# A change to a kernel

A Trainium2 kernel in Tile. Each change is traced through the code before it is run; then its result is given, and at the end why.

## The inputs

From the reference program:

~~~python
D_MODEL = 1024
BATCH = 1
SEQ = 1024
DEPTH = 1
DEC_BATCH = 8
DEC_SEQ = 4
PAST_LEN = 1024
PAGE_SIZE = 128
CHUNK = 128
A_GROUPS = 4
A_GROUP_DIM = 128
A_WIDTH = A_GROUPS * A_GROUP_DIM
HEAD_DIM = 64
KV_HEADS = 4
DIL_PAIRS = ((128, 1), (512, 4), (2048, 16))
N_DIL = len(DIL_PAIRS)
Q_HEADS = N_DIL * KV_HEADS
Q_W = Q_HEADS * HEAD_DIM
KV_W = KV_HEADS * HEAD_DIM
BAND = 128
MAX_WINDOW = 2048
C_WIDTH = 512
CONV_W = 3
D_FF = -(-(8 * D_MODEL) // (3 * 256)) * 256
EPS = 1e-6
SPLIT_SIZES = (A_WIDTH, A_WIDTH, Q_W, KV_W, KV_W, C_WIDTH, C_WIDTH, C_WIDTH, D_MODEL, D_MODEL, D_MODEL)
SPLIT_IDX = tuple(sum(SPLIT_SIZES[:i + 1]) for i in range(len(SPLIT_SIZES) - 1))
IN_W = sum(SPLIT_SIZES)
kernel_name = 'hybrid_gated_gmlp_dilated_conv_decoder_step'
_drawn_inputs = setup_inputs
def setup_inputs(seed: int = 0) -> dict:
    key = jax.random.key(seed)
    ks = jax.random.split(key, 24)
    f32 = jnp.float32
    def nrm(i, shape, scale):
        return jax.random.normal(ks[i], shape, f32) * scale
    win = min(MAX_WINDOW, PAST_LEN)
    return {
        'x_prompt': nrm(0, (BATCH, SEQ, D_MODEL), 1.0),
        'x_sample': nrm(1, (DEC_BATCH, DEC_SEQ, D_MODEL), 1.0),
        'cache_k_win': nrm(2, (DEPTH, DEC_BATCH, win, KV_HEADS, HEAD_DIM), 1.0),
        'cache_v_win': nrm(3, (DEPTH, DEC_BATCH, win, KV_HEADS, HEAD_DIM), 1.0),
        'state_conv': nrm(4, (DEPTH, DEC_BATCH, CONV_W - 1, C_WIDTH), 1.0),
        'g_pre_mix': 1.0 + nrm(5, (DEPTH, D_MODEL), 0.02),
        'g_post_mix': 1.0 + nrm(6, (DEPTH, D_MODEL), 0.02),
        'g_pre_ffn': 1.0 + nrm(7, (DEPTH, D_MODEL), 0.02),
        'g_post_ffn': 1.0 + nrm(8, (DEPTH, D_MODEL), 0.02),
        'w_in': nrm(9, (DEPTH, D_MODEL, IN_W), D_MODEL ** -0.5),
        'a_ln_g': 1.0 + nrm(10, (DEPTH, A_WIDTH), 0.02),
        'a_ln_b': nrm(11, (DEPTH, A_WIDTH), 0.02),
        'a_ws': nrm(12, (DEPTH, A_GROUPS, CHUNK, CHUNK), CHUNK ** -0.5),
        'a_bs': 1.0 + nrm(13, (DEPTH, A_GROUPS, CHUNK), 0.02),
        'c_conv_w': nrm(14, (DEPTH, CONV_W, C_WIDTH), CONV_W ** -0.5),
        'c_conv_b': nrm(15, (DEPTH, C_WIDTH), 0.02),
        'w_br_a': nrm(16, (DEPTH, A_WIDTH, D_MODEL), A_WIDTH ** -0.5),
        'w_br_b': nrm(17, (DEPTH, KV_W, D_MODEL), KV_W ** -0.5),
        'w_br_c': nrm(18, (DEPTH, C_WIDTH, D_MODEL), C_WIDTH ** -0.5),
        'b_gate': nrm(19, (DEPTH, 3 * D_MODEL), 0.02),
        'w_o': nrm(20, (DEPTH, D_MODEL, D_MODEL), D_MODEL ** -0.5),
        'w_ff_gate': nrm(21, (DEPTH, D_MODEL, D_FF), D_MODEL ** -0.5),
        'w_ff_up': nrm(22, (DEPTH, D_MODEL, D_FF), D_MODEL ** -0.5),
        'w_ff_down': nrm(23, (DEPTH, D_FF, D_MODEL), D_FF ** -0.5),
    }
def setup_inputs(seed=0):
    import zlib
    import numpy as np
    out = dict(_drawn_inputs(seed))
    spreads = {}
    factors = {'g_post_mix': 3.324,
     'g_pre_ffn': 3.443,
     'g_post_ffn': 56.138,
     'a_ln_g': 19.941,
     'a_ln_b': 20.26,
     'a_bs': 6.192,
     'c_conv_b': 4.378,
     'b_gate': 8.0}
    for name, (base, spread) in spreads.items():
        noise = np.random.default_rng([zlib.crc32(name.encode()), seed]).standard_normal(out[name].shape)
        drawn = base * np.exp(spread * noise) if base else spread * noise
        out[name] = jnp.asarray(drawn.astype(out[name].dtype))
    for name, factor in factors.items():
        out[name] = (out[name] * factor).astype(out[name].dtype)
    return out
~~~

## The kernel

This version passes the check below. Parts that the changes do not touch are left out, as marked.

~~~python
from contextlib import ExitStack, nullcontext
from itertools import chain
import concourse.bass as bass
import concourse.tile as tile
from concourse import mybir
from concourse._compat import with_exitstack
F32 = mybir.dt.float32
F32R = mybir.dt.float32r
AF = mybir.ActivationFunctionType
ALU = mybir.AluOpType
AX = mybir.AxisListType
P = 128
D = 1024
KD = D // P
TP = 1024
TS = 32
T = TP + TS
NB = 3
BW = T // NB
PB = (BW, BW, TP - 2 * BW)
LW = BW
QW = T // 4
QP = 288
H = 64
NKV = 4
AW = 512
FF = 2816
NF = FF // P
DIL = (1, 4, 16)
EPS = 1e-6
NEG = -1.0e30
REFETCH = 4
NKS = 672
SLOPES = [[2.0 ** (-8.0 * (g * NKV + h + 1) / 12.0) * DIL[g] for h in range(NKV)] for g in range(3)]
U_K, U_UA, U_Q, U_C, U_G = 0, 2, 6, 12, 24
U_BA, U_BC, U_BB = 48, 52, 56
U_O, U_FF = 58, 66
N_UNITS = U_FF + 2 * NF
NP = NF // 2
NC = (NP + 1) // 2
def _unit_order():
    n = [(u, False) for u in range(U_G)]
    n[U_UA + 1] = (U_UA + 1, True)
    n += [(u, False) for u in (U_G, U_G + 1, )]
    n += [(U_BA, False), (U_BB, False), (U_BA + 1, False), (U_BA + 2, False), (U_BB + 1, False), (U_BA + 3, False)]
    n += [(u, False) for u in range(U_BC, U_BC + 4)]
    n += [(U_O + f, f >= REFETCH) for f in range(KD)]
    n += [(U_O + f, False) for f in range(REFETCH)] * 3
    return n
@with_exitstack
def tile_decoder_step(ctx: ExitStack, tc: tile.TileContext, i, o):
    nc = tc.nc
    SB, PS = bass.MemoryType.SB, bass.MemoryType.PSUM
    cp = ctx.enter_context(tc.tile_pool(name="cp", bufs=1))
    up = ctx.enter_context(tc.tile_pool(name="up", bufs=32))
    wp = ctx.enter_context(tc.tile_pool(name="wp", bufs=3))
    sp = ctx.enter_context(tc.tile_pool(name="sp", bufs=2))
    front = ExitStack()
    vp = front.enter_context(tc.tile_pool(name="vp", bufs=3))
    banked = ExitStack()
    pp = banked.enter_context(tc.tile_pool(name="pp", bufs=2, space=PS))
    dp = ctx.enter_context(tc.tile_pool(name="dp", bufs=1, space=bass.MemoryType.DRAM))
    serial = [0]
    def nm(s):
        serial[0] += 1
        return f"{s}_{serial[0]}"
    def U(dt=F32, w=T):
        return up.tile([P, w], dt, tag="U", name=nm("U"))
    def V(dt=F32):
        return vp.tile([P, T], dt, tag="V", name=nm("V"))
    banks = {"mm": 2, "s": 4, "t": 1, "o": 1}
    turn = [0]
    def psum(tag=None):
        if tag is None:
            turn[0] += 1
            tag = ("mm", "s", "s")[turn[0] % 3]
        return pp.tile([P, 512], F32, tag=tag, name=nm(tag), bufs=banks[tag])
    def norm_bank():
        return psum("t")
    def const(name, shape, src=None, dt=F32):
        t = cp.tile(shape, dt, tag=name, name=name)
        if src is not None:
            fill(t, src)
        return t
    def small(shape, tag, bufs=2, dt=F32):
        return sp.tile(shape, dt, tag=tag, name=nm(tag), bufs=bufs)
    def tmp(tag="ta"):
        return small([P, 2 * QW], tag, 3)
    def claim(*tiles):
        for t in tiles:
            nc.gpsimd.memset(t[:, :1].bitcast(F32), 0.0)
    def split(x, hi, lo, eng=None):
        nc.scalar.copy(hi, x)
        (eng or nc.vector).tensor_tensor(out=lo, in0=x, in1=hi.bitcast(F32), op=ALU.subtract)
    as_written = [False]
    def matmul(*a, **k):
        ins = nc.tensor.matmul(*a, **k)
        return tc.keep_in_program_order(ins) if as_written[0] else ins
    def mm3(out, w, x, start, stop, onto=False):
        matmul(out, w[0], x[0], start=start, stop=False, skip_group_check=onto)
        matmul(out, w[0], x[1], start=False, stop=False, skip_group_check=onto)
        matmul(out, w[1], x[0], start=False, stop=stop, skip_group_check=onto)
    order = _unit_order()
    ready, fetched, pace = [], [0], [None]
    def load(n):
        raw = wp.tile([P, 1024], F32, tag="wr", name=nm("wr"), bufs=3)
        pace[0] = nc.sync.dma_start(out=raw, in_=i["w"][n])
        return raw
    def fill(out, in_):
        with tc.issue_after(pace[0].ins):
            nc.sync.dma_start(out=out, in_=in_)
    def fetch(n, spare=False, raw=None):
        raw = raw or load(n)
        if spare:
            kept = U_O <= n < U_O + REFETCH + 2
            hi, lo = (V(F32R) if kept else U(F32R))[:, :1024], (V(F32R) if n == U_O + REFETCH else U(F32R))[:, :1024]
        else:
            hi = wp.tile([P, 1024], F32R, tag="wh", name=nm("wh"), bufs=3)
            lo = wp.tile([P, 1024], F32R, tag="wl", name=nm("wl"), bufs=3)
        split(raw, hi, lo)
        return hi, lo
    def ahead(n):
        while len(ready) < n and fetched[0] < len(order):
            m, spare = order[fetched[0]]
            ready.append((m, fetch(m, spare)))
            fetched[0] += 1
    def unit(n, more=1):
        ahead(1 + more)
        m, halves = ready.pop(0)
        assert m == n, (m, n)
        return halves
    def bs(b):
        return slice(b * BW, (b + 1) * BW)
# ... lines 134 to 137 left out
    last = nc.scalar.activation(small([P, 12], "r4")[:, :4], ones[:, :4], AF.Square)
    def rstd(*sums, out=None, soon=True):
        w = sums[0].shape[-1]
        n = w // 32
        ps = norm_bank()
        with tc.high_priority() if soon else nullcontext():
            for q, s in enumerate(sums):
                matmul(ps[:, :w], ones, s, start=q == 0, stop=q == len(sums) - 1)
        t = tmp("tb")[:, :w]
        nc.vector.transpose(t, ps[:, :w])
        r = small([P, 12], "r4")[:, :n]
# ... lines 149 to 158 left out
    G_PM, G_QM, G_PF, G_QF, V_BG, V_CW, V_CB = 0, 8, 16, 24, 32, 56, 68
    def vec(off):
        return vecs[:, off : off + 1]
    h_hi = [U(F32R) for _ in range(KD)]
    h_lo = [U(F32R) for _ in range(KD)]
    def load_blk(src, parts=1, ts=None):
        ts = ts or [U() for _ in range(3)]
        for q in range(3):
            n = min(3, KD - 3 * q)
            step = n if parts == 1 else 1
            for c in range(0, n, step):
                nc.sync.dma_start(
                    out=ts[q][:, c * BW : (c + step) * BW], in_=src[:, 3 * q + c : 3 * q + c + step, :]
                )
        return ts
    def blk(ts, k):
        return ts[k // 3][:, (k % 3) * BW : (k % 3 + 1) * BW]
    def first_sums(xt):
        sums = []
        for q in range(2):
            ssum = small([P, LW], "ssum", 3)[:, :BW]
            for k in range(4 * q, 4 * q + 4):
                sq = ssum if k % 4 == 0 else tmp()[:, :BW]
                nc.scalar.activation(sq, blk(xt, k), AF.Square)
                if k % 4:
                    nc.vector.tensor_add(ssum, ssum, sq)
            sums.append(ssum)
        return sums
    def proj(w, b, ps):
        for k in range(KD):
            c = slice(k * P, (k + 1) * P)
            mm3(
                ps[:, :BW],
                (w[0][:, c], w[1][:, c]),
                (h_hi[k][:, bs(b)], h_lo[k][:, bs(b)]),
                k == 0,
                k == KD - 1,
            )
# ... lines 197 to 199 left out
    after = [last.ins]
    def then(f, *args):
        with tc.issue_after(after[0]):
            return f(*args)
    def scale_in(xt, k0, k1):
        for k in range(k0, k1):
            x, hi, lo = blk(xt, k), h_hi[k][:, bs(0)], h_lo[k][:, bs(0)]
            with tc.issue_after(after[0]):
                last = nc.scalar.activation(hi, x, AF.Copy, scale=vec(G_PM + k))
            after[0] = last.ins
            nc.vector.scalar_tensor_tensor(
                out=lo, in0=x, scalar=vec(G_PM + k), in1=hi.bitcast(F32), op0=ALU.mult, op1=ALU.subtract
            )
    def rows_norm(b, xt):
        rstd(*then(first_sums, xt), out=rb[:, bs(b)], soon=False)
    h_dram = dp.tile([P, KD, T], F32, tag="h_dram", name="h_dram")
    def normed(b, xt):
        for k in range(KD):
            x = blk(xt, k)
            nc.vector.scalar_tensor_tensor(
                out=x, in0=x, scalar=vec(G_PM + k), in1=rb[:, bs(b)], op0=ALU.mult, op1=ALU.mult
            )
            split(x, h_hi[k][:, bs(b)], h_lo[k][:, bs(b)])
# ... lines 223 to 230 left out
    raw = [wp.tile([P, 1024], F32, tag="wr", name=nm("wr"), bufs=3)]
# ... lines 232 to 237 left out
    w4 = [[wp.tile([P, 1024], F32R, tag=t, name=nm(t), bufs=3) for t in ("wh", "wl")]]
# ... lines 239 to 247 left out
    for b in range(NB):
        pss = [psum() for _ in range(4)]
        for f in range(2):
            proj(w4[f], b, pss[f])
# ... lines 252 to 258 left out
        for f in range(4):
            dst, ps = (kT[f] if f < 2 else uT[f - 2])[:, bs(b)], pss[f][:, :BW]
            if b == 0:
                nc.vector.tensor_tensor(out=dst, in0=ps, in1=rb[:, bs(0)], op=ALU.mult)
                ps = dst
            elif f < 2:
# ... lines 265 to 270 left out
    HV = (AW + 256) // 2
    def wv_half(c):
        wv = []
        for k2 in range(KD // 2):
            raw = wp.tile([P, 1024], F32, tag="wr", name=nm("wr"), bufs=3)
            nc.sync.dma_start(out=raw[:, : 2 * HV], in_=i["wv"][c, k2])
            hi, lo = U(F32R), U(F32R)
            split(raw[:, : 2 * HV], hi[:, : 2 * HV], lo[:, : 2 * HV])
            for q in range(2):
                wv.append((hi[:, q * HV : (q + 1) * HV], lo[:, q * HV : (q + 1) * HV]))
        return wv
    hs = wp.tile([P, 1024], F32R, tag="wh", name=nm("wh"), bufs=3)
# ... lines 283 to 289 left out
    v_dram = dp.tile([TP, 256], F32, tag="v_dram", name="v_dram")
    v_smp = const("v_smp", [TS, 256])
    gv = [U(F32, 1024) for _ in range(5)]
    def gvt(n):
        return gv[n // 2][:, (n % 2) * AW : (n % 2 + 1) * AW]
    mv = const("mv", [P, 9, 2])
    nc.vector.memset(mv, 1.0)
    def va_stats(n, rows):
        st = small([P, 6], "bst")
        nc.vector.bn_stats(out=st[:rows], in_=gvt(n)[:rows])
        nc.vector.bn_aggr(out=mv[:rows, n, :], in_=st[:rows])
# ... lines 301 to 356 left out
        fill=0.0,
# ... lines 358 to 365 left out
        fill=0.0,
# ... lines 367 to 389 left out
    outs = dp.tile([10, P, T], F32, tag="outs", name="outs")
# ... lines 391 to 404 left out
        ps = psum("s")
# ... lines 406 to 415 left out
    st_dram = dp.tile([TP, 3, 8], F32, tag="st_dram", name="st_dram")
    oT = [[None, None] for _ in range(3)]
    def regroup(dst, ps, g, b):
        d, n0, n = DIL[g], b * BW, PB[b]
        nc.vector.tensor_scalar(
            out=dst[:, :TP].rearrange("p (c a) -> p c a", c=d)[:, :, n0 // d : (n0 + n) // d],
            in0=ps[:, :n].rearrange("p (a c) -> p c a", c=d),
            scalar1=H ** -0.5,
            scalar2=None,
            op0=ALU.mult,
        )
# ... lines 427 to 446 left out
    for g in range(3):
# ... lines 448 to 475 left out
        for hp in range(2):
# ... lines 477 to 503 left out
            for n in range(8):
# ... lines 505 to 508 left out
                if n % 2 == 0:
                    pss = [psum("s"), psum("s")]
                pt = tmp()[:, :512].rearrange("p (h k) -> p h k", h=2)
                nmax = small([P, 2], "nmax", 4)
                for h in range(2):
                    hs_ = slice(h * 64, (h + 1) * 64)
                    ps = pss[h][:, (n % 2) * 256 : (n % 2) * 256 + nk * P]
                    nc.tensor.matmul(
                        ps,
                        qT[hs_, n * P : (n + 1) * P],
                        kg[hp][hs_, k0 : k0 + nk * P],
                        start=True,
                        stop=True,
                    )
                    nc.vector.tensor_tensor_reduce(
# ... lines 524 to 527 left out
                        scalar=-3.0e38,
                        op0=ALU.add,
                        op1=ALU.max,
                        accum_out=stg[:, n, hp * 2 + h : hp * 2 + h + 1],
                    )
                nc.vector.tensor_scalar(
                    out=nmax, in0=stg[:, n, hp * 2 : hp * 2 + 2], scalar1=-1.0, scalar2=None, op0=ALU.mult
                )
                for h in range(2):
# ... lines 537 to 543 left out
                    )
                tp = psum("t")
                for h in range(2):
                    for c in range(nk):
                        at = (h * nk + c) * P
                        last = nc.tensor.transpose(tp[:, at : at + P], pt[:, h, c * P : (c + 1) * P], ident)
                pT = tmp("tb")
                nc.vector.tensor_copy(pT[:, : 2 * nk * P], tp[:, : 2 * nk * P])
                late.append((n, nk, pT))
                if n % 2 and n > 1:
                    with tc.issue_after(last.ins):
                        for _ in range(2):
# ... lines 556 to 574 left out
    def sample_set(se):
        hp, bg = se // 2, se % 2
        msk = U()
        fill(msk[:, :NKS], i["maskS"][se])
        kv = [U() for _ in range(5)]
        for q in range(5):
            fill(kv[q][:, :1024], i["kv"][hp, bg, q])
        if se == 0:
            fill(hmask, i["hmask"])
        for _ in range(3):
            yield
        pa, pb = psum("s"), psum("s")
        rows = [slice(32 * j, 32 * j + 32) for j in range(4)]
        qb = [qs[:, hp, bg * 4 + j, :] for j in range(4)]
        for j, r in enumerate(rows):
            nc.tensor.matmul(
                pa[r, :512], qb[j], kv[j // 2][:, (j % 2) * 512 : (j % 2 + 1) * 512], start=True, stop=True
            )
        for j, r in enumerate(rows):
            nc.tensor.matmul(pb[r, :P], qb[j], kv[2][:, j * P : (j + 1) * P], start=True, stop=True)
        for j, r in enumerate(rows):
            nc.tensor.matmul(pb[r, P : P + TS], qb[j], kS[:, hp, :], start=True, stop=True)
        s = msk
        m0 = small([P, 1], "m0")
        m = stS[:, 0, se : se + 1]
        nc.vector.tensor_tensor_reduce(
            out=s[:, :512], in0=pa, in1=msk[:, :512], scale=1.0, scalar=-3.0e38,
            op0=ALU.add, op1=ALU.max, accum_out=m0,
        )
        nc.vector.tensor_tensor_reduce(
            out=s[:, 512:NKS], in0=pb[:, :160], in1=msk[:, 512:NKS], scale=1.0, scalar=m0,
            op0=ALU.add, op1=ALU.max, accum_out=m,
        )
        nm_ = small([P, 1], "nms")
        nc.vector.tensor_scalar(out=nm_, in0=m, scalar1=-1.0, scalar2=None, op0=ALU.mult)
        nc.scalar.activation(
            s[:, :NKS], s[:, :NKS], AF.Exp, bias=nm_, accum_out=stS[:, 1, se : se + 1]
        )
        yield
        pT = U()
        tp = psum("t")
        for c in range(4):
            nc.tensor.transpose(tp[:, c * P : (c + 1) * P], s[:, c * P : (c + 1) * P], ident)
        nc.vector.tensor_copy(pT[:, :512], tp)
        tp = psum("t")
        nc.tensor.transpose(tp[:, :P], s[:, 512:640], ident)
        nc.tensor.transpose(tp[:TS, P : 2 * P], s[:, 640:NKS], ident)
        nc.vector.tensor_copy(pT[:, 512:640], tp[:, :P])
        nc.vector.tensor_copy(pT[:TS, 640:768], tp[:TS, P : 2 * P])
        yield
        po = psum("o")
        for c in range(5):
            for j, r in enumerate(rows):
                m = j * 5 + c + 4
                vc = kv[2 + m // 8][:, (m % 8) * P : (m % 8 + 1) * P]
                nc.tensor.matmul(
                    po[r, :P], pT[:, c * P + 32 * j : c * P + 32 * j + 32], vc,
                    start=c == 0, stop=False,
                )
        for j, r in enumerate(rows):
            nc.tensor.matmul(
                po[r, :P], pT[:TS, 640 + 32 * j : 640 + 32 * j + 32], v_smp[:, hp * P : (hp + 1) * P],
                start=False, stop=True,
            )
        nc.scalar.copy(oS[:, se, :], po[:, :P])
        yield
    def branch_in(o0, nk, xs):
        ts = [U() for _ in range(nk)]
        for k, t in enumerate(ts):
            fill(t, outs[o0 + k])
        for t in ts:
            yield
            xs.append((U(F32R), U(F32R)))
            split(t, *xs[-1])
    def mix_groups():
# ... lines 650 to 666 left out
        for g in range(3):
            dst = den if g == 0 else dtmp
            nc.vector.tensor_tensor(out=dst, in0=rw[:, :, g * 4 : g * 4 + 4], in1=dn[g], op=ALU.mult)
            if g:
                nc.vector.tensor_add(den, den, dtmp)
        nc.vector.reciprocal(den, den)
        for g in range(3):
            s = rw[:, :, g * 4 : g * 4 + 4]
            nc.vector.tensor_tensor(out=s, in0=s, in1=den, op=ALU.mult)
        yield
        yield
        rT = U(F32R, TP)[:12], U(F32R, TP)[:12]
        for half in range(2):
            tp = psum("t")
            for n in range(4):
                nc.tensor.transpose(tp[:12, n * P : (n + 1) * P], rw[:, half * 4 + n, :], ident)
# ... lines 683 to 686 left out
        for hp in range(2):
            for g in range(3):
                for half in range(2):
                    ps = psum("s")
                    for q in range(2):
                        nc.tensor.matmul(
# ... lines 693 to 703 left out
                    if g == 0:
                        nc.vector.tensor_tensor(out=dst, in0=ps, in1=oT[0][hp][:, half * 512 : (half + 1) * 512], op=ALU.mult)
                    else:
                        t5 = tmp("tb")[:, :512]
                        nc.vector.tensor_tensor(
                            out=t5.rearrange("p (a c) -> p a c", c=d), in0=psv, in1=src, op=ALU.mult
                        )
                        nc.vector.tensor_add(dst, dst, t5)
                yield
            nc.scalar.dma_start(out=outs[4 + hp][:, :TP], in_=ob[hp][:, :TP])
    def sample_sum():
        tp = psum("t")
        nc.tensor.transpose(tp[:4, :P], stS[:, 0, :], ident)
        nc.tensor.transpose(tp[:4, P : 2 * P], stS[:, 1, :], ident)
        sT = tmp()[:4, : 2 * P]
        nc.vector.tensor_copy(sT, tp[:4, : 2 * P])
        mv4 = sT[:, :P].rearrange("p (j g x) -> p j g x", j=4, x=8)
# ... lines 721 to 724 left out
        nc.vector.tensor_tensor(out=mxs, in0=mxs, in1=mv4[:, :, 2, :], op=ALU.max)
        ws = tmp()[:4, :P]
        nc.vector.memset(ws, 0.0)
        wv4 = ws.rearrange("p (j g x) -> p j g x", j=4, x=8)
        for g in range(3):
            nc.vector.tensor_tensor(out=wv4[:, :, g, :], in0=mv4[:, :, g, :], in1=mxs, op=ALU.subtract)
        nc.scalar.activation(ws, ws, AF.Exp)
        dsum = small([4, 4, 8], "dsum", 1)
        dt2 = small([4, 4, 8], "dt2", 1)
        for g in range(3):
            dst = dsum if g == 0 else dt2
            nc.vector.tensor_tensor(out=dst, in0=wv4[:, :, g, :], in1=dv4[:, :, g, :], op=ALU.mult)
            if g:
                nc.vector.tensor_add(dsum, dsum, dt2)
        nc.vector.reciprocal(dsum, dsum)
        for g in range(3):
            nc.vector.tensor_tensor(out=wv4[:, :, g, :], in0=wv4[:, :, g, :], in1=dsum, op=ALU.mult)
        yield
        tp = psum("t")
        nc.tensor.transpose(tp[:, :4], ws, ident[:4, :4])
        rS = small([P, 4], "rS", 1)
        nc.vector.tensor_copy(rS, tp[:, :4])
        for hp in range(2):
            yield
            ps = psum("t")
            for bg in range(2):
                se = hp * 2 + bg
                nc.vector.scalar_tensor_tensor(
                    out=oS[:, se, :], in0=oS[:, se, :], scalar=rS[:, se : se + 1], in1=hmask, op0=ALU.mult, op1=ALU.mult
                )
                nc.tensor.matmul(ps[:, bg * 16 : bg * 16 + 16], oS[:, se, :], selS, start=True, stop=True)
            obs = small([P, TS], "obs")
            nc.scalar.copy(obs, ps[:, :TS])
            nc.scalar.dma_start(out=outs[4 + hp][:, TP:], in_=obs)
    cst = const("cst", [P, 4, 8, 2], i["cst"])
    convo = const("convo", [P, 4, 18])
    def conv(f, z, yb):
        zs = small([P, 8, 6], "zs")
        nc.vector.tensor_copy(zs[:, :, 0:2], cst[:, f])
        nc.vector.tensor_copy(zs[:, :, 2:6], z[:, TP:].rearrange("p (b t) -> p b t", t=4))
        nc.vector.tensor_copy(convo[:, f, 0:2], z[:, TP - 2 : TP])
        nc.vector.tensor_copy(convo[:, f, 2:18].rearrange("p (b t) -> p b t", t=2), zs[:, :, 4:6])
        yield
        y = V()
        cw = [vec(V_CW + 3 * f + t) for t in range(3)]
        cb_ = vec(V_CB + f)
        nc.vector.tensor_scalar(
            out=y[:, :TP], in0=z[:, :TP], scalar1=cw[2], scalar2=cb_, op0=ALU.mult, op1=ALU.add
        )
        ys = y[:, TP:].rearrange("p (b t) -> p b t", t=4)
        nc.vector.tensor_scalar(
            out=ys, in0=zs[:, :, 2:6], scalar1=cw[2], scalar2=cb_, op0=ALU.mult, op1=ALU.add
        )
        for s in (1, 2):
            nc.vector.scalar_tensor_tensor(
                out=y[:, s:TP], in0=z[:, : TP - s], scalar=cw[2 - s], in1=y[:, s:TP], op0=ALU.mult, op1=ALU.add
            )
            nc.vector.scalar_tensor_tensor(
                out=ys, in0=zs[:, :, 2 - s : 6 - s], scalar=cw[2 - s], in1=ys, op0=ALU.mult, op1=ALU.add
            )
            yield
        nc.vector.tensor_mul(y, y, yb)
        nc.scalar.dma_start(out=outs[6 + f], in_=y)
        if f == 3:
            nc.scalar.dma_start(out=o["conv"], in_=convo)
        yield
    attn = chain(mix_groups(), *(sample_set(se) for se in range(4)), sample_sum())
    taps = iter(())
    def tick():
        next(taps, None)
        next(attn, None)
    sets = [[None] * 8, [None] * 8]
    def qs_(q):
        return slice(q * QW, (q + 1) * QW)
    def put(n, x, s):
        hi, lo = U(F32R), U(F32R)
        split(x, hi, lo)
        sets[s][n] = [(hi[:, qs_(k)], lo[:, qs_(k)]) for k in range(4)]
    def halves(s, b11, b21, b12, b22):
        def sub(out, a, b):
            nc.vector.tensor_tensor(out=out, in0=a, in1=b, op=ALU.subtract)
        sub(b12, b12, b11)
        sub(b22, b22, b12)
        yield
        sub(b11, b22, b11)
        sub(b21, b21, b22)
        put(2, b22, s)
        yield
        put(3, b11, s)
        put(4, b12, s)
        yield
        put(5, b21, s)
        yield
    turns, wx = {"wr": 0, "wh": 0, "wl": 0}, None
    def ring(tag, dt=F32R):
        turns[tag] += wx is not None
        if turns[tag] % 4 == 1:
            return wx.tile([P, 1024], dt, tag=tag + "x", name=nm(tag), bufs=1)
        return wp.tile([P, 1024], dt, tag=tag, name=nm(tag), bufs=3)
    def pair():
        return pf.tile([P, 1024], F32, tag="pair", name=nm("pair"), bufs=4)
    def raw_unit(n):
        t = ring("wr", F32)
        pace[0] = nc.sync.dma_start(out=t, in_=i["w"][n])
        return t
    def halved(n0, n1, spare):
        r0, r1 = raw_unit(n0), raw_unit(n1)
        a, b = slice(0, 512), slice(512, 1024)
        out = {}
        def parts(n, x, tiles, c):
            hi, lo = tiles[0][:, c], tiles[1][:, c]
            split(x, hi, lo)
            out[n] = hi, lo
        def total(out, x, y, op):
            nc.vector.tensor_tensor(out=out, in0=x, in1=y, op=op)
        t = ring("wh"), ring("wl")
        parts(0, r0[:, a], t, a)
        s1 = tmp("tb")[:, :512]
        total(s1, r1[:, a], r1[:, b], ALU.add)
        total(r1[:, a], r0[:, a], r1[:, a], ALU.subtract)
        total(r0[:, a], s1, r0[:, a], ALU.subtract)
        parts(2, r0[:, a], t, b)
        t = ring("wh"), ring("wl")
        parts(1, r0[:, b], t, a)
        parts(3, r1[:, a], t, b)
        total(r0[:, b], r0[:, b], r0[:, a], ALU.subtract)
        h1 = spare(F32R)
        split(s1, h1[:, a], h1[:, b])
        out[4] = h1[:, a], h1[:, b]
        t = ring("wh"), ring("wl")
        parts(5, r1[:, b], t, a)
        parts(6, r0[:, b], t, b)
        return out
    def banks_for(ss):
        return psum() if len(ss) == 1 else pair()
    def product(ps, w, n, ss, start=True):
        for e, s in enumerate(ss):
            out = ps[:, e * 512 : e * 512 + QW]
            for k in range(4):
                c = slice(k * P, (k + 1) * P)
                mm3(out, (w[n][0][:, c], w[n][1][:, c]), sets[s][n][k], start and k == 0, k == 3, onto=not start)
    def by_set(x, ss):
        return x.rearrange("p (s h t) -> p s h t", s=2, h=2)[:, ss[0] : ss[0] + len(ss)]
    beside = [iter(())]
    def seven(w, ss, c11, c22, c21, c12):
        n = len(ss)
        def view(ps):
            return ps.rearrange("p (s t) -> p s t", s=n)[:, :, :QW]
        def e(tag):
            return tmp(tag).rearrange("p (s t) -> p s t", s=2)[:, :n]
        def add(out, ps, y):
            nc.vector.tensor_tensor(out=out, in0=view(ps), in1=y, op=ALU.add)
        p1, u2, u3 = e("ta"), e("tb"), e("ta")
        A, B = banks_for(ss), banks_for(ss)
        product(A, w, 0, ss)
        nc.scalar.copy(p1, view(A))
        next(beside[0], None)
        product(B, w, 2, ss)
        add(u2, B, p1)
        next(beside[0], None)
        product(A, w, 1, ss, start=False)
        c11(view(A))
        next(beside[0], None)
        C, E = banks_for(ss), banks_for(ss)
        product(C, w, 3, ss)
        add(u3, C, u2)
        product(E, w, 4, ss)
        t22 = c22(None)
        t22 = e("tb") if t22 is None else t22
        add(t22, E, u3)
        c22(t22)
        product(C, w, 5, ss, start=False)
        c21(view(C), u2)
        product(E, w, 6, ss, start=False)
        c12(view(E), u2, t22)
    def left(gen):
        for _ in gen:
            pass
    def quarters(s):
        ts = []
        for q in (2 * s, 2 * s + 1):
            for c in range(2):
                t = (V if q == 2 and c else U)()
                fill(t.rearrange("p (f t) -> p f t", f=4), h_dram[:, 4 * c : 4 * c + 4, qs_(q)])
                ts.append(t)
        return ts
    others = iter(())
    for f in range(4):
        z, yb = U(), U()
        for q, dst in enumerate((z, yb)):
            w = unit(U_C + 3 * f + q)
            for b in range(NB):
                ps = psum("mm")
                proj(w, b, ps)
                nc.scalar.copy(dst[:, bs(b)], ps[:, :BW])
                tick()
                if f == 3:
                    next(others, None)
        w = unit(U_C + 3 * f + 2)
        for b in range(NB):
            ps = psum("mm")
            proj(w, b, ps)
            nc.vector.tensor_tensor(out=z[:, bs(b)], in0=ps[:, :BW], in1=z[:, bs(b)], op=ALU.mult)
            tick()
        left(taps)
        taps = conv(f, z, yb)
        if f == 2:
            left(attn)
            others = halves(0, *quarters(0))
    left(others)
    sig_dram = dp.tile([24, P, T], F32, tag="sig_dram", name="sig_dram")
    def bias_of(u):
        return vec(V_BG + (u if u < 8 else u + 8 if u < 16 else u - 8))
    def sigmoid(out, ps, u):
        nc.scalar.activation(out, ps, AF.Sigmoid, bias=bias_of(u))
    for s in range(2):
        even, odd = qs_(2 * s), qs_(2 * s + 1)
        sets[s][0] = [(h_hi[k][:, even], h_lo[k][:, even]) for k in range(4)]
        sets[s][1] = [(h_hi[k][:, even], h_lo[k][:, even]) for k in range(4, KD)]
        sets[s][6] = [(h_hi[k][:, odd], h_lo[k][:, odd]) for k in range(4, KD)]
    as_written[0] = True
    for u in range(2):
        sig, w = V(), unit(U_G + u)
        for b in range(NB):
            ps = psum()
            proj(w, b, ps)
            sigmoid(sig[:, bs(b)], ps[:, :BW], u)
            if u == 0 and b == 0:
                left(taps)
                others = halves(1, *quarters(1))
            next(others, None)
        nc.scalar.dma_start(out=sig_dram[u], in_=sig)
    left(others)
    banked.close()
    mid = ExitStack()
    pf = mid.enter_context(tc.tile_pool(name="pf0", bufs=4, space=PS, reuse_waits="tile"))
    def gates(w, u, ss, a0, a1):
        v0, v1 = by_set(a0, ss), by_set(a1, ss)
        def add(out, ps, u2, u):
            nc.vector.tensor_tensor(out=out, in0=ps, in1=u2, op=ALU.add)
            sigmoid(out, out, u)
        def c22(t):
            if t is not None:
                sigmoid(t, t, u + 1)
            return v1[:, :, 1]
        seven(
            w, ss, lambda ps: sigmoid(v0[:, :, 0], ps, u), c22,
            lambda ps, u2: add(v1[:, :, 0], ps, u2, u + 1),
            lambda ps, u2, t: add(v0[:, :, 1], ps, u2, u),
        )
    for u in range(2, 24, 2):
        w = halved(U_G + u, U_G + u + 1, V)
        a0, a1 = V(), V()
        gates(w, u, (0, 1), a0, a1)
        nc.scalar.dma_start(out=sig_dram[u], in_=a0)
        nc.scalar.dma_start(out=sig_dram[u + 1], in_=a1)
    mid.close()
    banked = ExitStack()
    pp = banked.enter_context(tc.tile_pool(name="pp1", bufs=2, space=PS, reuse_waits="tile"))
    mg = []
    def gated(u):
        sig = V()
        fill(sig, sig_dram[u])
        return sig
    def merge(j, ts, sig, w, xs, first=False):
        ps = psum()[:, : ts.stop - ts.start]
        nk = len(xs)
        for k in range(nk):
            c = ((j % (KD // nk)) * nk + k) * P
            mm3(
                ps, (w[0][:, c : c + P], w[1][:, c : c + P]), (xs[k][0][:, ts], xs[k][1][:, ts]),
                k == 0, k == nk - 1,
            )
        dst, s = mg[j][:, ts], sig[:, ts]
        nc.vector.tensor_tensor(out=dst if first else s, in0=ps, in1=s, op=ALU.mult)
        if not first:
            nc.vector.tensor_add(dst, dst, s)
    xs_a, xs_b, xs_c = [], [], []
    coming = chain(branch_in(0, 4, xs_a), branch_in(4, 2, xs_b), branch_in(6, 4, xs_c))
    for _ in range(7):
        next(coming)
    for j in range(KD):
        sig_a, sig_b = gated(j), gated(16 + j)
        if j % 2 == 0:
            wa = unit(U_BA + j // 2)
        if j % 4 == 0:
            wb = unit(U_BB + j // 4)
        mg.append(U())
        for b in range(NB):
            merge(j, bs(b), sig_a, wa, xs_a, True)
        for b in range(NB):
            merge(j, bs(b), sig_b, wb, xs_b)
        next(coming, None)
    left(coming)
    def qblk(ts, k):
        return ts[k // 4][:, (k % 4) * QW : (k % 4 + 1) * QW]
    mx_hi, mx_lo = ([[U(F32R), U(F32R)] for _ in range(4)] for _ in range(2))
    for j in range(KD):
        sig = gated(8 + j)
        if j % 2 == 0:
            wbr = unit(U_BC + j // 2)
        if j < KD - 1:
            for b in range(NB):
                merge(j, bs(b), sig, wbr, xs_c)
        for q in range(4):
            if j == KD - 1:
                merge(j, qs_(q), sig, wbr, xs_c)
            split(mg[j][:, qs_(q)], qblk(mx_hi[q], j), qblk(mx_lo[q], j))
    x1_dram = dp.tile([P, KD, T], F32, tag="x1_dram", name="x1_dram")
    mixes, held, squares = [None] * 4, [], [None]
    def wo_mm(q, f0, f1):
        if f0 == 0:
            mixes[q] = [U(), U()], [U(), U()], tmp("tb")
            first = qblk(mixes[q - 1][0] if q else mx_hi[0], 0)[:, :1].bitcast(F32)
            for t in (*mixes[q][0], *mixes[q][1]):
                nc.scalar.copy(t[:, :1], first)
            for c in range(2):
                nc.sync.dma_start(out=mixes[q][1][c], in_=i["xQ"][q, c])
        mix, _, ssum = mixes[q]
        for f in range(f0, f1):
            if q == 0 or f < REFETCH:
                w = unit(U_O + f)
                if f >= REFETCH:
                    held.append(w)
            else:
                w = held[f - REFETCH]
            ps = psum()[:, :QW]
            for k in range(KD):
                c = slice(k * P, (k + 1) * P)
                mm3(ps, (w[0][:, c], w[1][:, c]), (qblk(mx_hi[q], k), qblk(mx_lo[q], k)), k == 0, k == KD - 1)
            nc.scalar.activation(qblk(mix, f), ps, AF.Copy, scale=vec(G_QM + f))
            if f % 2 == 0:
                squares[0] = tmp() if f else ssum
            sq = squares[0]
            nc.scalar.activation(sq[:, f % 2 * QW : (f % 2 + 1) * QW], ps, AF.Square)
            if f % 2 and f > 1:
                nc.vector.tensor_add(ssum, ssum, sq)
    def folded(s):
        nc.vector.tensor_add(s[:, :QW], s[:, :QW], s[:, QW:])
        return s[:, :QP]
    def by_token(x, r):
        v = x.rearrange("p (f t) -> p f t", f=4)
        nc.vector.tensor_tensor(out=v, in0=v, in1=r[:, :QW].unsqueeze(1).to_broadcast([P, 4, QW]), op=ALU.mult)
    def wo_norm(q):
        mix, x, ssum = mixes[q]
# ... lines 1070 to 1072 left out
        for c in range(2):
            by_token(mix[c], r)
            nc.vector.tensor_add(mix[c], mix[c], x[c])
            for h in range(2):
                sq = tmp() if s2 else tmp("tb")
                nc.scalar.activation(sq, mix[c][:, 2 * h * QW : 2 * (h + 1) * QW], AF.Square)
                if s2:
# ... lines 1080 to 1091 left out
        for c in range(2):
            v = x[c].rearrange("p (f t) -> p f t", f=4)
            nc.vector.tensor_tensor(
                out=v, in0=mix[c].rearrange("p (f t) -> p f t", f=4),
                in1=r[:, :QW].unsqueeze(1).to_broadcast([P, 4, QW]), op=ALU.mult,
            )
            for f in range(4 * c, 4 * c + 4):
# ... lines 1099 to 1101 left out
    def part(*gens):
        for g in gens:
            if next(g, 1) is None:
                return
    t_dram = dp.tile([7, NC, P, T], F32, tag="t_dram", name="t_dram")
    def gate_up(f, w, ss, a):
        av = by_set(a, ss)
        def up(ps, u2):
            t = tmp("ta").rearrange("p (s t) -> p s t", s=2)[:, : len(ss)]
            nc.vector.tensor_tensor(out=t, in0=ps, in1=u2, op=ALU.add)
            nc.vector.tensor_tensor(out=av[:, :, 0], in0=t, in1=av[:, :, 0], op=ALU.mult)
        def gate(ps, u2, t22):
            nc.vector.tensor_tensor(out=av[:, :, 1], in0=ps, in1=u2, op=ALU.add)
            nc.scalar.activation(av[:, :, 1], av[:, :, 1], AF.Silu)
            nc.vector.tensor_tensor(out=av[:, :, 1], in0=t22, in1=av[:, :, 1], op=ALU.mult)
        seven(w, ss, lambda ps: nc.scalar.activation(av[:, :, 0], ps, AF.Silu), lambda t: None, up, gate)
    def spill(f, a):
        p, v = f // 2, by_set(a, (0, 1))
        def out(n, x):
            at = t_dram[n, p // 2, :, p % 2 * 2 * QW : (p % 2 + 1) * 2 * QW]
            nc.scalar.dma_start(out=at.rearrange("p (s t) -> p s t", s=2), in_=x)
        def sub(n, x, y, z):
            nc.vector.tensor_tensor(out=x, in0=y, in1=z, op=ALU.subtract)
            out(n, x)
        if f % 2 == 0:
            out(0, v[:, :, 0])
            evens.append(v)
            return iter(())
        out(6, v[:, :, 1])
        out(1, v[:, :, 0])
        b11, b12, b21, b22 = *(evens[p][:, :, h] for h in range(2)), *(v[:, :, h] for h in range(2))
        def parts():
            sub(4, b12, b12, b11)
            sub(2, b22, b22, b12)
            yield
            sub(3, b11, b22, b11)
            sub(5, b21, b21, b22)
            yield
        return parts()
    evens = []
    DIRECT = 2
    todo = []
    def tock():
        for g in todo:
            if next(g, 1) is None:
                return
    for q in range(4):
# ... lines 1149 to 1155 left out
    def as_is(f):
        r = raw_unit(U_FF + f)
        hi = V(F32R)[:, :1024] if f > 1 else ring("wh")
        lo = V(F32R)[:, :1024] if f == 3 else ring("wl")
        split(r, hi, lo)
        return hi, lo
    def quarter(w, q, a):
        for half in range(2):
            ps = psum()[:, :QW]
            for k in range(KD):
                c = slice(k * P, (k + 1) * P)
                x = sets[q // 2][((0, 1), (7, 6))[q % 2][k // 4]][k % 4]
                mm3(ps, (w[half][0][:, c], w[half][1][:, c]), x, k == 0, k == KD - 1)
            if half:
                nc.vector.tensor_tensor(out=a[:, qs_(q)], in0=ps, in1=a[:, qs_(q)], op=ALU.mult)
            else:
                nc.scalar.activation(a[:, qs_(q)], ps, AF.Silu)
            tock()
    firsts = []
    todo.append(halves(0, *mixes[0][1], *mixes[1][1]))
    for f in range(DIRECT):
        w = as_is(2 * f), as_is(2 * f + 1)
# ... lines 1178 to 1181 left out
    for g in todo:
        for _ in g:
            pass
    todo = [halves(1, *mixes[2][1], *mixes[3][1])]
    w = halved(U_FF + 2 * DIRECT, U_FF + 2 * DIRECT + 1, U)
    for f, (v, a) in enumerate(firsts):
        quarter(v, 3, a)
# ... lines 1189 to 1192 left out
    gate_up(DIRECT, w, (0,), a)
    left(beside[0])
    gate_up(DIRECT, w, (1,), a)
    beside[0] = spill(DIRECT, a)
    front.close()
    banked.close()
    wx = ctx.enter_context(tc.tile_pool(name="wx", bufs=1, reuse_waits="tile"))
    mid = ExitStack()
    pf = mid.enter_context(tc.tile_pool(name="pf", bufs=4, space=PS, reuse_waits="tile"))
    s1_dram = dp.tile([NC, P, 1024], F32, tag="s1_dram", name="s1_dram")
    ORDER = (0, 1, 2, 3, 5, 4, 6)
    steps = [(n, c) for n in ORDER for c in range(NC)]
    a11, a12 = [None] * NC, [None] * NC
    def tiles_of(c):
        return min(2, NP - 2 * c)
    def coming_in(n, c):
        nk = tiles_of(c)
        t = U()
        nc.sync.dma_start(out=t[:, : nk * 2 * QW], in_=t_dram[n, c, :, : nk * 2 * QW])
        rs = []
        for src in {0: (0,), 1: (1,), 2: (2, 3), 3: (2,), 5: (3,), 4: (-1,), 6: ()}[n]:
            r = U() if n < 2 else ring("wr", F32)
            r = r[:, : nk * 512]
            nc.sync.dma_start(out=r, in_=(i["wd"][src] if src >= 0 else s1_dram)[c, :, : nk * 512])
            rs.append(r)
        return t[:, : nk * 2 * QW], rs
    def operands(n, c, t, rs):
        def total(out, x, y, op):
            nc.vector.tensor_tensor(out=out, in0=x, in1=y, op=op)
# ... lines 1222 to 1225 left out
        elif n == 2:
            s1, r = rs
            total(s1, s1, r, ALU.add)
            nc.scalar.dma_start(out=s1_dram[c, :, : s1.shape[1]], in_=s1)
            total(r, s1, a11[c], ALU.subtract)
# ... lines 1231 to 1239 left out
        if n == 1:
            total(r, r, a11[c], ALU.add)
        elif n == 4:
            total(a12[c], a12[c], r, ALU.subtract)
# ... lines 1244 to 1246 left out
    loads, made = {}, {}
    def prepare(m, ahead=4, ready=3):
        for e in range(m, min(m + ahead, len(steps))):
            if e not in loads:
                loads[e] = coming_in(*steps[e])
        for e in range(m, min(m + ready + (m > len(steps) - 5), len(steps))):
            if e not in made:
                made[e] = operands(*steps[e], *loads[e])
    def starting():
        prepare(0, 2, 0)
        yield
        prepare(0, 3, 1)
        yield
    for f in range(DIRECT + 1, NF):
        w = halved(U_FF + 2 * f, U_FF + 2 * f + 1, U)
        a = U()
        if f == NF - 1:
            beside[0] = chain(beside[0], starting())
        gate_up(f, w, (0, 1), a)
        left(beside[0])
        beside[0] = spill(f, a)
    left(beside[0])
    mid.close()
    pd = ctx.enter_context(tc.tile_pool(name="pd", bufs=1, space=PS, reuse_waits="tile"))
    def bank(j):
        return pd.tile([P, 512], F32, tag=f"bank{j}", name=nm("bank"), bufs=1)
    def onto_bank(j, n, c, ops):
        w, x = ops
        nk = tiles_of(c)
        fresh = n in (0, 2, 3, 4)
        for k in range(nk):
            cw = slice(k * 512 + j % 4 * P, k * 512 + (j % 4 + 1) * P)
            cx = slice(k * 2 * QW + j // 4 * QW, k * 2 * QW + (j // 4 + 1) * QW)
            mm3(
                banks8[j][:, :QW], (w[0][:, cw], w[1][:, cw]), (x[0][:, cx], x[1][:, cx]),
                fresh and c == 0 and k == 0, c == NC - 1 and k == nk - 1, onto=not fresh,
            )
    acc = [[None, None] for _ in range(4)]
    def part_of(q, c, f):
        if acc[q][c] is None:
            acc[q][c] = U()
        return acc[q][c][:, f * QW : (f + 1) * QW]
    def taken(j, n):
        s, f = j // 4, j % 4
        ps, u = banks8[j][:, :QW], part_of(2 * s + 1, 0, f)
        if n < 2:
            nc.scalar.copy(u if n == 0 else part_of(2 * s, 0, f), ps)
            return
        out = {2: u, 6: u, 5: part_of(2 * s, 1, f)}.get(n)
        if out is None:
            out = part_of(2 * s + 1, 1, f)
        nc.vector.tensor_tensor(out=out, in0=ps, in1=out if n in (2, 4, 6) else u, op=ALU.add)
# ... lines 1299 to 1361 left out
_OUTS = {
# ... lines 1363 to 1422 left out
def cache_positions():
    return list(range(512, TP)) + [16 * m + r for r in range(4) for m in range(32)]
# ... lines 1425 to 1427 left out
    def cols(w, c0, n=P):
        k = w.shape[0] // P
        return w[:, c0 : c0 + n].reshape(k, P, n).transpose(1, 0, 2).reshape(P, k * n)
# ... lines 1431 to 1448 left out
    def fvec(v):
        return v.reshape(-1, P).T
# ... lines 1451 to 1478 left out
def kernel(**inputs):
# ... lines 1480 to 1486 left out
    for n, v in given.items():
        v = np.ascontiguousarray(v)
        arrays[f"in_{n}"] = v
        ins[n] = nc.dram_tensor(f"in_{n}", v.shape, mybir.dt.from_np(v.dtype), kind="ExternalInput").ap()
    for n, s in _OUTS.items():
        outs[n] = nc.dram_tensor(f"out_{n}", s, F32, kind="ExternalOutput").ap()
# ... lines 1493 to 1498 left out
    conv = r["out_conv"].transpose(2, 1, 0).reshape(18, 512)
# ... lines 1500 to 1512 left out
~~~

## The check

Each version is built for the chip and then run in the instruction-level simulator with its race detector on. The run must end, and the outputs must be finite and agree with the reference within bounds. A version can fail by a data race, a semaphore race, a deadlock, NaN or inf, wrong values, a read of memory that it has not written, or a refusal by the build. The simulator fills memory that was never written with NaN and refuses most reads of bytes that still belong to an earlier tile. Tile gives a tile its slot at its first write; tiles of one tag take their slots in the order in which the code first writes them, while other ready work may be reordered; a deadlock over slots is found when the kernel is built. The race detector takes semaphore waits and drains, with what follows from them, as order. Queue order serves between TensorE's matmuls and transposes, except in the row-tile case below; on another engine it does not order a compute instruction's write after an earlier compute instruction's read, whatever the distance. It also counts as data races, when nothing orders them, two engines on one PSUM bank and 32-partition quadrant, reads included; two matmuls from different row tiles of one tiling mode into one bank and quadrant; and two Pool instructions in which different Q7 cores both read or both write the same 16 partitions, the cores being counted from each operand's start partition. A wait on an engine's compute instruction covers its earlier compute instructions. Most reads of SBUF or PSUM bytes last written under another tensor's name are refused, padding included.

## Change 1, to the kernel above

~~~diff
--- before.py
+++ after.py
@@ -39,7 +39,7 @@
 NP = NF // 2
 NC = (NP + 1) // 2
 def _unit_order():
-    n = [(u, False) for u in range(U_G)]
+    n = [(u, False) for u in range(U_C + 6)]
     n[U_UA + 1] = (U_UA + 1, True)
     n += [(u, False) for u in (U_G, U_G + 1, )]
     n += [(U_BA, False), (U_BB, False), (U_BA + 1, False), (U_BA + 2, False), (U_BB + 1, False), (U_BA + 3, False)]
@@ -758,14 +758,14 @@
             nc.scalar.dma_start(out=outs[4 + hp][:, TP:], in_=obs)
     cst = const("cst", [P, 4, 8, 2], i["cst"])
     convo = const("convo", [P, 4, 18])
-    def conv(f, z, yb):
+    def conv(f, z, yb, room):
         zs = small([P, 8, 6], "zs")
         nc.vector.tensor_copy(zs[:, :, 0:2], cst[:, f])
         nc.vector.tensor_copy(zs[:, :, 2:6], z[:, TP:].rearrange("p (b t) -> p b t", t=4))
         nc.vector.tensor_copy(convo[:, f, 0:2], z[:, TP - 2 : TP])
         nc.vector.tensor_copy(convo[:, f, 2:18].rearrange("p (b t) -> p b t", t=2), zs[:, :, 4:6])
         yield
-        y = V()
+        y = room()
         cw = [vec(V_CW + 3 * f + t) for t in range(3)]
         cb_ = vec(V_CB + f)
         nc.vector.tensor_scalar(
@@ -792,6 +792,7 @@
     taps = iter(())
     def tick():
         next(taps, None)
+        next(attn, None)
         next(attn, None)
     sets = [[None] * 8, [None] * 8]
     def qs_(q):
@@ -908,8 +909,9 @@
                 fill(t.rearrange("p (f t) -> p f t", f=4), h_dram[:, 4 * c : 4 * c + 4, qs_(q)])
                 ts.append(t)
         return ts
-    others = iter(())
-    for f in range(4):
+    def second():
+        yield from halves(1, *quarters(1))
+    for f in range(2):
         z, yb = U(), U()
         for q, dst in enumerate((z, yb)):
             w = unit(U_C + 3 * f + q)
@@ -918,8 +920,6 @@
                 proj(w, b, ps)
                 nc.scalar.copy(dst[:, bs(b)], ps[:, :BW])
                 tick()
-                if f == 3:
-                    next(others, None)
         w = unit(U_C + 3 * f + 2)
         for b in range(NB):
             ps = psum("mm")
@@ -927,11 +927,9 @@
             nc.vector.tensor_tensor(out=z[:, bs(b)], in0=ps[:, :BW], in1=z[:, bs(b)], op=ALU.mult)
             tick()
         left(taps)
-        taps = conv(f, z, yb)
-        if f == 2:
-            left(attn)
-            others = halves(0, *quarters(0))
-    left(others)
+        taps = conv(f, z, yb, V)
+    left(attn)
+    others = chain(halves(0, *quarters(0)), second())
     sig_dram = dp.tile([24, P, T], F32, tag="sig_dram", name="sig_dram")
     def bias_of(u):
         return vec(V_BG + (u if u < 8 else u + 8 if u < 16 else u - 8))
@@ -949,11 +947,12 @@
             ps = psum()
             proj(w, b, ps)
             sigmoid(sig[:, bs(b)], ps[:, :BW], u)
-            if u == 0 and b == 0:
-                left(taps)
-                others = halves(1, *quarters(1))
+            next(taps, None)
             next(others, None)
+            if b:
+                next(others, None)
         nc.scalar.dma_start(out=sig_dram[u], in_=sig)
+    left(taps)
     left(others)
     banked.close()
     mid = ExitStack()
@@ -972,6 +971,42 @@
             lambda ps, u2: add(v1[:, :, 0], ps, u2, u + 1),
             lambda ps, u2, t: add(v0[:, :, 1], ps, u2, u),
         )
+    conv_dram = dp.tile([4, P, T], F32, tag="conv_dram", name="conv_dram")
+    def plain(w, ss, a0, a1):
+        v0, v1 = by_set(a0, ss), by_set(a1, ss)
+        def add(out, ps, u2):
+            nc.vector.tensor_tensor(out=out, in0=ps, in1=u2, op=ALU.add)
+        seven(
+            w, ss, lambda ps: nc.scalar.copy(v0[:, :, 0], ps), lambda t: v1[:, :, 1],
+            lambda ps, u2: add(v1[:, :, 0], ps, u2),
+            lambda ps, u2, t: add(v0[:, :, 1], ps, u2),
+        )
+    def times(w, ss, a0, a1):
+        v0, v1 = by_set(a0, ss), by_set(a1, ss)
+        def mult(out, x):
+            nc.vector.tensor_tensor(out=out, in0=x, in1=out, op=ALU.mult)
+        def added(out, ps, u2):
+            t = tmp("ta").rearrange("p (s t) -> p s t", s=2)[:, : len(ss)]
+            nc.vector.tensor_tensor(out=t, in0=ps, in1=u2, op=ALU.add)
+            mult(out, t)
+        def c12(ps, u2, t22):
+            added(v0[:, :, 1], ps, u2)
+            mult(v1[:, :, 1], t22)
+        seven(
+            w, ss, lambda ps: mult(v0[:, :, 0], ps), lambda t: None,
+            lambda ps, u2: added(v1[:, :, 0], ps, u2), c12,
+        )
+    z = V(), V()
+    w = halved(U_C + 6, U_C + 9, V)
+    for s in range(2):
+        plain(w, (s,), *z)
+    times(halved(U_C + 8, U_C + 11, V), (0, 1), *z)
+    yb = V(), V()
+    for k in range(2):
+        nc.scalar.dma_start(out=conv_dram[k], in_=z[k])
+    plain(halved(U_C + 7, U_C + 10, V), (0, 1), *yb)
+    for k in range(2):
+        nc.scalar.dma_start(out=conv_dram[2 + k], in_=yb[k])
     for u in range(2, 24, 2):
         w = halved(U_G + u, U_G + u + 1, V)
         a0, a1 = V(), V()
@@ -1000,7 +1035,16 @@
         if not first:
             nc.vector.tensor_add(dst, dst, s)
     xs_a, xs_b, xs_c = [], [], []
-    coming = chain(branch_in(0, 4, xs_a), branch_in(4, 2, xs_b), branch_in(6, 4, xs_c))
+    coming = chain(
+        branch_in(0, 4, xs_a), branch_in(4, 2, xs_b), branch_in(6, 2, xs_c), iter((None,) * 3), branch_in(8, 2, xs_c)
+    )
+    def conv_late(k):
+        z, yb = U(), U()
+        fill(z, conv_dram[k])
+        fill(yb, conv_dram[2 + k])
+        yield
+        yield from conv(2 + k, z, yb, U)
+    taps = chain(conv_late(0), conv_late(1))
     for _ in range(7):
         next(coming)
     for j in range(KD):
@@ -1012,8 +1056,11 @@
         mg.append(U())
         for b in range(NB):
             merge(j, bs(b), sig_a, wa, xs_a, True)
+            next(taps, None)
         for b in range(NB):
             merge(j, bs(b), sig_b, wb, xs_b)
+        if j == 3:
+            left(taps)
         next(coming, None)
     left(coming)
     def qblk(ts, k):
~~~

### Trace

1. Hunks in order.
- `_unit_order`: 18 leading units (`U_C + 6`) instead of 24.
- `conv`: takes `room`, so `y` can be tag V or U.
- `tick`: advances `attn` twice.
- conv loop: two trips, no `others` inside. Afterwards `left(attn)` and a chain of two `halves`.
- gate loop u = 0, 1: steps `taps` and `others`, then `left(taps)`.
- New block after `pf0` opens: `conv_dram`, `plain`, `times`, three `halved` calls on units 18/21, 20/23 and 19/22. It uses tags V, wr, wh, wl, ta, tb and PSUM.
- `branch_in` chain is split, with three idle steps.
- `conv_late`: reads `conv_dram` and runs conv 2 and 3 beside the first merge loop.

2. Unit queue. The list is 0..17, then 24, 25, then U_BA = 48. `unit(n)` is called for U_C+0..5, 24, 25, and the assert `m == n` holds. `unit(24)` calls `ahead(2)`: `ready` is [24, 25], and 24 is popped. `unit(25)` calls `ahead(2)` again: `ready` is [25, 48], and 25 is popped. Unit 48 is not spare, so `fetch` writes one wh and one wl tile for it. Its first reader is `merge`, after `mid.close()`. During the whole new block one of three wh slots and one of three wl slots therefore belong to unit 48.

3. U count in the gate loop. h_hi and h_lo hold 16. `halves(0)` yields four times; the fifth step starts `second()` at u=0, b=2. Then 16 + 8 for set 0 + 3 U from `quarters(1)` + `yb` of f=1 make 28; `z` was last read in that trip's s=2 tap. At u=1, b=0 the multiply frees `yb`. `put(2)` makes 29, then b22 goes, 28. `put(3)` makes 30, then b11 goes, 29. `put(4)` makes 31, then b12 goes, 30. `put(5)` makes 32, with b21 in V. The 32 slots suffice.

4. V count. First writes run y0, sig0, y1, the quarter's V, sig1. y0 leaves through its DMA before the fourth is needed, and sig0 before the fifth. Three slots suffice. In the new block the first `halved` writes h1, then z0 and z1 are written: three. The next h1 waits for the first one's last product. `yb` waits for the two stores of z, which are already in the code. Is the second h1 ever held up by z? No, it takes h1's own slot.

5. Layout. `by_set` splits 1056 columns into (s, h, 264), which is natural token order. c11, c22, c21 and c12 of `plain` write the same quadrants as `gates`. `times` multiplies z by units 20 and 23, as the removed loop did. `added` takes `tmp("ta")` twice; p1 is gone by the second. The values agree.

6. Which wh tiles does the first `halved` need? `t` is taken three times: t1 holds parts 0 and 2, t2 holds parts 1 and 3, t3 holds parts 5 and 6. At that time `wx` is None, so `turns` stays 0 and `ring` always returns `wp.tile(... bufs=3)`. With unit 48 the demand is four on three slots. For a single `seven` over (0, 1) the order is 0, 2, 1, 3, 4, 5, 6: t1 is finished after product 2, and t3 takes its slot before product 5. That closes it for `times` and the last `plain`, and for the gates loop.

7. The first new use differs: `for s in range(2): plain(w, (s,), *z)`. One `w` serves two calls. The matmuls are 0, 2, 1, 3, 4, 5, 6 for s=0, then the same for s=1. t1 is read again by products 0 and 2 of s=1, and t2 by products 1 and 3 of s=1. t3's first write, `parts(5, ...)`, needs a slot from unit 48, t1 or t2.
- Unit 48: released only after the U_BA merges, later in code.
- t1: released after product 2 of s=1.
- t2: released after product 3 of s=1.

8. Can s=1's products run before s=0's product 5? `as_written[0] = True` was set before the gate loop, so every `matmul` goes through `tc.keep_in_program_order(ins)`. Product 5 of s=0 precedes product 0 of s=1, and product 5 reads t3. So t3 waits for t1, t1 for products of s=1, those for product 5 of s=0, and that for t3. The wl ring has the same cycle. The one printed single-set pair, `gate_up(DIRECT, w, (0,), a)` and `(1,)`, runs when `order` is exhausted, so all three slots can serve its `w`.

9. A second oddity in the same calls: `banks_for` gives `psum()` for one set, and `psum` draws on `pp`, whose `banked.close()` has already run; `pf0` is open and `pp1` comes later. How the builder treats a tile from a closed pool is not shown. It could be refused outright, or its slot never given. This adds a competing build failure but does not remove the cycle.

10. The late part, briefly. `conv_late` fills z and yb from `conv_dram`, written by the four stores. It yields once, plus four from `conv`: ten steps for two chunks, and merge trips j=0..3 give 12, then `left(taps)` at j=3. outs[8] and outs[9] are read by the last `branch_in`, and the three `None` steps put it after that. Seven steps come before the loop (4 + 2 + 1), one more completes `branch_in(6, 2)` at j=0, j=1..3 take the idle ones, and the fills of outs[8] come at the end of j=3, after `left(taps)`. The order is right.

11. Weighing. The slot cycle on wh and wl is certain, and PE program order leaves no other schedule; it is found when the kernel is built. The closed PSUM pool might stop the build earlier as a refusal, which rests on unseen builder behaviour. The forecast is a deadlock over slots.

Verdict before the run: it deadlocks (chance of passing: 4 in 100).

### Result

The version was refused by the build.

~~~text
AssertionError: assertion failed: !self.released
  line 979, in plain: seven(
  line 879, in seven: A, B = banks_for(ss), banks_for(ss)
  line 860, in banks_for: return psum() if len(ss) == 1 else pair()
  line 77, in psum: return pp.tile([P, 512], F32, tag=tag, name=nm(tag), bufs=banks[tag])
~~~

## Trying a fix

Step 9 found this fault. Line 979 is `plain`'s `seven(`; one set sends `banks_for` (860) to `psum` (77), whose `pp` is `released`. A repair must use `pair()` of open `pf0`. Passing both sets does that and also removes step 7's reuse of `w`.

~~~diff
--- before.py
+++ after.py
@@ -999,6 +999,5 @@
     z = V(), V()
     w = halved(U_C + 6, U_C + 9, V)
-    for s in range(2):
-        plain(w, (s,), *z)
+    plain(w, (0, 1), *z)
     times(halved(U_C + 8, U_C + 11, V), (0, 1), *z)
     yb = V(), V()
~~~

Every `seven` under `pf0` now takes `pair()`, four tiles of two banks. With unit 48 holding one wh and one wl slot, the third operand tile takes the first's slot after product 2, as in the gates loop. V stays at three: h1, z0, z1. U can reach 32 of 32 before the block, which adds none. What remains is a fault that the early refusal hid, in the gate loop's slots or `conv_late`; the counts speak against one. Chance of passing: 82 in 100.

The patched version passed the check.

The run confirms that two-set passes through `pf0` remove the refusal and that the patched version has no other fault that the check finds; it was not run on a chip. It does not test the slot cycle. The patch cures the fault, and gives up the separate pass per set. "A repair must use `pair()`" is too strong: a one-set call placed before `banked.close()` would also find its pool open. `banks_for` stays unsafe for one set under `pf0`.

## Why change 1 failed

A released pool hands out no tile; the rule comes from the message. A one-set call therefore needs the pool bound to `pp` to be open. Before the change every `seven` under `pf0` came from `gates` with two sets, and the one-set `gate_up(DIRECT, ...)` calls ran after `pp1` was opened and before it was closed.

On a chip. The build refuses this version, so no program exists and nothing reaches a chip.

The trace in hindsight. Step 9 found the cause: "`psum` draws on `pp`, whose `banked.close()` has already run". The weighing in step 11 went wrong. It put a slot cycle first and called the refusal dependent on "unseen builder behaviour". The call `pp.tile` is made while the kernel is being traced, and scheduling happens only on leaving the TileContext, so a refusal at that call must come before any slot deadlock. Whether a closed pool refuses was the open question. Closing each pool before its successor opens over PSUM pointed that way.

The cycle of steps 6 to 8 was not run. Its count, four wh tiles on three slots under program order, stands on the printed code. The patched version avoids it: with one pass over both sets, no product that reads the first tile comes after product 5.

Step 10 counts one trip short: the step at j=0 only reaches the second `yield` of `branch_in(6, 2)`, which completes at j=1, the steps at j=1..3 return the three `None`, and the fills of outs[8] come at the end of j=4, still after `left(taps)`, so its conclusion on the order holds.

To carry over. When code is moved between the closing of one tile pool and the opening of the next, follow every helper it calls to the pool variable it draws on, for each argument length used, and check that this pool is open there. A refusal at a `tile` call during tracing comes before any deadlock over slots.
